# A change to a kernel

A Trainium2 kernel in Tile. Each change is traced through the code before it is run; then its result is given, and at the end why.

## The inputs

From the reference program:

~~~python
D_MODEL = 2048
BATCH = 1
SEQ = 256
DEPTH = 1
DEC_BATCH = 8
DEC_SEQ = 8
PAST_LEN = 1024
PAGE_SIZE = 128
D_CONV = D_MODEL // 2
CONV_WIDTH = 3
HEAD_DIM = 64
N_HEADS = (D_MODEL // 2) // HEAD_DIM
N_KV_HEADS = N_HEADS // 4
GROUP = N_HEADS // N_KV_HEADS
D_ATTN = N_HEADS * HEAD_DIM
D_KV = N_KV_HEADS * HEAD_DIM
WINDOW = 128
NUM_BUCKETS = 32
MAX_DISTANCE = 128
D_FF = -(-8 * D_MODEL // (3 * 256)) * 256
EPS = 1e-6
SPLIT_SIZES = (D_CONV, D_CONV, D_CONV, D_ATTN, D_KV, D_KV, D_MODEL, D_MODEL)
D_IN_PROJ = 3 * D_CONV + D_ATTN + 2 * D_KV + 2 * D_MODEL
kernel_name = 'hybrid_shortconv_swa_sink_decoder_step'
_drawn_inputs = setup_inputs
def setup_inputs(seed: int = 0) -> dict:
    key = jax.random.key(seed)
    ks = jax.random.split(key, 20)
    f32 = jnp.float32
    wc = min(WINDOW, PAST_LEN)
    def nrm(k, shape, scale):
        return jax.random.normal(k, shape, f32) * scale
    return {
        'x_prompt': nrm(ks[0], (BATCH, SEQ, D_MODEL), 1.0),
        'x_sample': nrm(ks[1], (DEC_BATCH, DEC_SEQ, D_MODEL), 1.0),
        'cache_k': nrm(ks[2], (DEPTH, DEC_BATCH, wc, N_KV_HEADS, HEAD_DIM), 1.0),
        'cache_v': nrm(ks[3], (DEPTH, DEC_BATCH, wc, N_KV_HEADS, HEAD_DIM), 1.0),
        'state_conv': nrm(ks[4], (DEPTH, DEC_BATCH, CONV_WIDTH - 1, D_CONV), 1.0),
        'rel_bias': nrm(ks[5], (NUM_BUCKETS, N_HEADS), 0.5),
        'w_in': nrm(ks[6], (DEPTH, D_MODEL, D_IN_PROJ), D_MODEL ** -0.5),
        'w_conv': nrm(ks[7], (DEPTH, CONV_WIDTH, D_CONV), CONV_WIDTH ** -0.5),
        'w_conv_out': nrm(ks[8], (DEPTH, D_CONV, D_MODEL), D_CONV ** -0.5),
        'sinks': nrm(ks[9], (DEPTH, N_HEADS), 0.5),
        'w_attn_out': nrm(ks[10], (DEPTH, D_ATTN, D_MODEL), D_ATTN ** -0.5),
        'w_o': nrm(ks[11], (DEPTH, D_MODEL, D_MODEL), D_MODEL ** -0.5),
        'g_mix': 1.0 + nrm(ks[12], (DEPTH, D_MODEL), 0.02),
        'g_ffn': 1.0 + nrm(ks[13], (DEPTH, D_MODEL), 0.02),
        'w_gate': nrm(ks[14], (DEPTH, D_MODEL, D_FF), D_MODEL ** -0.5),
        'w_up': nrm(ks[15], (DEPTH, D_MODEL, D_FF), D_MODEL ** -0.5),
        'w_down': nrm(ks[16], (DEPTH, D_FF, D_MODEL), D_FF ** -0.5),
        'g_final': 1.0 + nrm(ks[17], (D_MODEL,), 0.02),
    }
def setup_inputs(seed=0):
    import zlib
    import numpy as np
    out = dict(_drawn_inputs(seed))
    spreads = {}
    factors = {'sinks': 8.0, 'g_ffn': 4.149, 'g_final': 2.825}
    for name, (base, spread) in spreads.items():
        noise = np.random.default_rng([zlib.crc32(name.encode()), seed]).standard_normal(out[name].shape)
        drawn = base * np.exp(spread * noise) if base else spread * noise
        out[name] = __import__('jax').numpy.asarray(drawn.astype(out[name].dtype))
    for name, factor in factors.items():
        out[name] = (out[name] * factor).astype(out[name].dtype)
    return out
~~~

## The kernel

This version passes the check below.

~~~python
import math
from contextlib import ExitStack
import concourse.bass as bass
import concourse.tile as tile
from concourse import mybir
from concourse._compat import with_exitstack
F32 = mybir.dt.float32
F32R = mybir.dt.float32r
AF = mybir.ActivationFunctionType
ALU = mybir.AluOpType
AX = mybir.AxisListType
PSUM = bass.MemoryType.PSUM
D = 2048
TP, NB, TS = 256, 8, 8
T = TP + NB * TS
DC = 1024
NH, NKV, HD, GRP = 16, 4, 64, 4
DKV = NKV * HD
WIN = 128
NBK = 32
FF = 5632
EPS = 1e-6
NEG = -1.0e30
P = 128
KC = D // P
CW = 256
KT = 4
O_B, O_C, O_H, O_Q = 0, DC, 2 * DC, 3 * DC
O_K = O_Q + NH * HD
O_V = O_K + DKV
O_GC = O_V + DKV
O_GA = O_GC + D
EL = 384
TOK = [(0, 128), (128, 128), (256, 64)]
@with_exitstack
def hybrid_layer(ctx: ExitStack, tc: tile.TileContext, a: dict, o: list):
    nc = tc.nc
    y_p, y_s, nk_p, nv_p, ncv_p, nk_s, nv_s, ncv_s = o
    w_in = a["w_in"][0]
    w_co = a["w_conv_out"][0]
    w_ao = a["w_attn_out"][0]
    w_o = a["w_o"][0]
    w_g = a["w_gate"][0]
    w_u = a["w_up"][0]
    w_d = a["w_down"][0]
    cst = ctx.enter_context(tc.tile_pool(name="cst", bufs=1))
    wp = ctx.enter_context(tc.tile_pool(name="wp", bufs=3))
    wk = ctx.enter_context(tc.tile_pool(name="wk", bufs=2))
    acc = ctx.enter_context(tc.tile_pool(name="acc", bufs=4, space=PSUM))
    aux = ctx.enter_context(tc.tile_pool(name="aux", bufs=4, space=PSUM))
    dr = ctx.enter_context(tc.tile_pool(name="dr", bufs=1, space=bass.MemoryType.DRAM))
    def ps_acc(name):
        return acc.tile([P, 512], F32, tag="acc", name=name)
    def ps_aux(name):
        return aux.tile([P, 512], F32, tag="aux", name=name)
    uid = [0]
    def u(s):
        uid[0] += 1
        return f"{s}_{uid[0]}"
    def after(*marks):
        es = ExitStack()
        for m in marks:
            es.enter_context(tc.issue_after(m.ins))
        return es
    UL = TP + 2 + NB * (TS + 2)
    def tmp(tag, name):
        return wk.tile([P, UL], F32, tag=tag, name=u(name))
    def raw_tile():
        return wp.tile([P, KT, CW], F32, tag="wraw", name=u("wraw"), bufs=4)
    def part_tiles():
        hi = wp.tile([P, KT, CW], F32R, tag="whi", name=u("whi"), bufs=3)
        lo = wp.tile([P, KT, CW], F32R, tag="wlo", name=u("wlo"), bufs=3)
        return hi, lo
    def split_to(hi, lo, src):
        last["hi"] = nc.scalar.activation(hi, src, AF.Copy)
        last["lo"] = nc.vector.tensor_sub(lo, src, hi.bitcast(F32))
    def load_cols(w, k0, n, c0, behind=()):
        raw = raw_tile()
        nc.sync.dma_start(
            raw[:, :n, :],
            w[k0 * P:(k0 + n) * P, c0:c0 + CW].rearrange("(k p) n -> p k n", p=P),
        )
        hi, lo = part_tiles()
        with after(*behind):
            split_to(hi[:, :n, :], lo[:, :n, :], raw[:, :n, :])
        return hi, lo
    side_work = [None]
    pending = []
    last = {}
    def tick():
        if side_work[0] is not None:
            with after(*last.values()):
                next(side_work[0], None)
    def product(load, nk, xh, xl, name, tiles=None, loaded=None, before=None, late=None):
        ps = [ps_acc(u(name)) for _ in range(2)]
        k0 = 0
        for n in tiles or [min(KT, nk - k) for k in range(0, nk, KT)]:
            hi, lo = load(k0, n)
            if loaded:
                loaded()
            order = [(k, c) for k in range(n) for c in range(2)]
            if k0 + n == nk:
                order.sort(key=lambda kc: kc[1])
            for k, c in order:
                kc = k0 + k
                if before and c == 0:
                    before(kc)
                if late and k0 + n == nk and (k, c) == (2, 1):
                    late(ps)
                for i, (w, x) in enumerate(((hi, xh), (hi, xl), (lo, xh))):
                    last["mm"] = nc.tensor.matmul(
                        ps[c][:, :T], w[:, k, c * P:(c + 1) * P], x(kc),
                        start=(kc == 0 and i == 0), stop=(kc == nk - 1 and i == 2),
                    )
            k0 += n
            while pending:
                with after(last["lo"]):
                    pending.pop(0)()
            tick()
        return ps
    def flip(ap):
        *rest, (step, n) = ap.ap
        return bass.AP(ap.tensor, ap.offset + (n - 1) * step, [*rest, (-step, n)])
    ident = cst.tile([P, P], F32, name="ident")
    nc.gpsimd.memset(ident, 0.0)
    ident_in = nc.gpsimd.affine_select(
        out=ident, in_=ident, compare_op=ALU.not_equal, fill=1.0, base=0, pattern=[[-1, P]],
        channel_multiplier=1,
    )
    ones = cst.tile([P, P], F32, name="ones")
    nc.vector.memset(ones, 1.0)
    busy = cst.tile([P, 512], mybir.dt.bfloat16, name="busy")
    nc.vector.memset(busy, 1.0)
    vecs = cst.tile([P, 56], F32, name="vecs")
    g_mix = vecs[:, 0:16]
    g_ffn = vecs[:, 16:32]
    wcv = vecs[:, 32:56]
    st_sb = cst.tile([P, 8, 2 * NB], F32, name="st_sb")
    sink_bc = cst.tile([P, NH], F32, name="sink_bc")
    nsink = cst.tile([P, NH], F32, name="nsink")
    sink_s = cst.tile([P, 1], F32, name="sink_s")
    bias_s = cst.tile([P, WIN + TS], F32, name="bias_s")
    blk = cst.tile([64, NB], F32, name="blk")
    rb = cst.tile([P, T], F32, name="rb")
    rbsq = cst.tile([P, T], F32, name="rbsq")
    rbq = cst.tile([P, T], F32, name="rbq")
    def rstd_of(ss, shape, name, pool, out=None):
        v = pool.tile(shape, F32, tag=f"rs_v{shape[1]}", name=u(name))
        nc.vector.tensor_scalar(v, ss, 1.0 / D, EPS, op0=ALU.mult, op1=ALU.add)
        return inv_root(v, shape, name, pool, out)
    def inv_root(v, shape, name, pool, out=None):
        s = pool.tile(shape, F32, tag=f"rs_s{shape[1]}", name=u(name))
        r = pool.tile(shape, F32, tag=f"rs_r{shape[1]}", name=u(name))
        last["root"] = nc.scalar.activation(s, v, AF.Sqrt)
        nc.vector.reciprocal(r, s)
        nc.vector.scalar_tensor_tensor(s, r, -0.5, r, op0=ALU.mult, op1=ALU.mult)
        nc.vector.tensor_mul(s, s, v)
        out = r if out is None else out
        last["inv"] = nc.vector.scalar_tensor_tensor(out, s, 1.5, r, op0=ALU.add, op1=ALU.mult)
        return out
    xp = ctx.enter_context(tc.tile_pool(name="xp", bufs=1))
    xh_t = xp.tile([P, KC, T], F32R, tag="xh", name="xh_t")
    xl_t = xp.tile([P, KC, T], F32R, tag="xl", name="xl_t")
    hT = xp.tile([P, KC, T], F32, name="hT")
    e_scr = dr.tile([NH, EL], F32, name="e_scr")
    def xh(kc):
        return xh_t[:, kc, :]
    def xl(kc):
        return xl_t[:, kc, :]
    def in_pair(c0, name, **kw):
        return product(lambda k0, n: load_cols(w_in, k0, n, c0), KC, xh, xl, name, **kw)
    zp = ExitStack()
    zz = zp.enter_context(tc.tile_pool(name="zz", bufs=1, side="right"))
    qs = zz.tile([P, 2, NB, GRP * TS], F32, name="qs")
    kT = zz.tile([P, 2, T], F32, name="kT")
    vT = zz.tile([P, 2, T], F32, name="vT")
    vn = [zz.tile([P, DKV], F32, name=f"vn{t}") for t in range(3)]
    sp = ExitStack()
    st = sp.enter_context(tc.tile_pool(name="st", bufs=1))
    vrow = st.tile([56, P], F32, name="vrow")
    xs = [st.tile([P, D], F32, name=f"x{t}") for t in range(3)]
    nc.vector.memset(xs[2][64:, :], 0.0)
    XB = [2, 2, 4, 4, 4]
    def x_load(i):
        cs = slice(sum(XB[:i]) * P, sum(XB[:i + 1]) * P)
        for t, (t0, tn) in enumerate(TOK):
            src = a["x_prompt"][0, t0:t0 + tn, :] if t < 2 else a["x_sample"].flatten_outer_dims()
            eng = nc.scalar if (i, t) in ((0, 1), (0, 2), (1, 2)) else nc.sync
            eng.dma_start(xs[t][:tn, cs], src[:, cs])
    nc.scalar.dma_start(vrow[0:16, :], a["g_mix"][0].rearrange("(k p) -> k p", p=P))
    x_load(0)
    wm = ps_aux("wm")
    for _ in range(9):
        nc.tensor.matmul(wm, busy[:, :P], busy, start=True, stop=True)
    pv = ps_aux("pv")
    nc.tensor.transpose(pv[:, 0:16], vrow[0:16, :], ident[:16, :16])
    vecs_in = nc.vector.tensor_copy(g_mix, pv[:, 0:16])
    mark = {}
    def x_prep(kc):
        pt = ps_aux(u("pt"))
        with after(*((last["mm"],) if kc > 1 else ())):
            for t in range(3):
                nc.tensor.transpose(pt[:, t * P:(t + 1) * P], xs[t][:, kc * P:(kc + 1) * P], ident)
        m1 = nc.scalar.activation(xh_t[:, kc, :], pt[:, :T], AF.Copy, scale=g_mix[:, kc:kc + 1])
        m2 = nc.vector.scalar_tensor_tensor(
            xl_t[:, kc, :], pt[:, :T], g_mix[:, kc:kc + 1], xh_t[:, kc, :].bitcast(F32),
            op0=ALU.mult, op1=ALU.subtract,
        )
        mark[kc] = (m1, m2)
        nc.vector.tensor_copy(hT[:, kc, :], pt[:, :T])
    CK = 2 * DKV
    def load_kv(k0, n):
        raw = wp.tile([P, KT // 2, CK], F32, tag="wraw", name=u("wraw"), bufs=4)
        nc.sync.dma_start(
            raw[:, :n, :], w_in[k0 * P:(k0 + n) * P, O_K:O_K + CK].rearrange("(k p) n -> p k n", p=P)
        )
        hi = wp.tile([P, KT // 2, CK], F32R, tag="whi", name=u("whi"), bufs=3)
        lo = wp.tile([P, KT // 2, CK], F32R, tag="wlo", name=u("wlo"), bufs=3)
        with after(*((vecs_in,) if k0 == 0 else mark[k0])):
            split_to(hi[:, :n, :], lo[:, :n, :], raw[:, :n, :])
        return hi, lo
    def kv_product(tiles, x_after):
        ps = [ps_acc(u("kv")) for _ in range(4)]
        x_prep(0)
        x_prep(1)
        k0 = 0
        for i, n in enumerate(tiles):
            hi, lo = load_kv(k0, n)
            for b in x_after.get(i, ()):
                x_load(b)
            order = [(k, c) for k in range(n) for c in range(4)]
            if k0 + n == KC:
                order.sort(key=lambda kc: kc[1])
            for k, c in order:
                kc = k0 + k
                if k0 + n == KC and (k, c) == (0, 2):
                    tick()
                if c == 3 and kc + 2 < KC:
                    x_prep(kc + 2)
                for m, (w, x) in enumerate(((hi, xh), (hi, xl), (lo, xh))):
                    with after(*((mark["prb"],) if k0 + n == KC and c == 3 else ())):
                        last["mm"] = nc.tensor.matmul(
                            ps[c][:, :T], w[:, k, c * P:(c + 1) * P], x(kc),
                            start=(kc == 0 and m == 0), stop=(kc == KC - 1 and m == 2),
                        )
            k0 += n
            if k0 < KC:
                tick()
        return ps
    srow = st.tile([2 * NB, DC], F32, name="srow")
    rel = st.tile([NBK, NH], F32, name="rel")
    oh = st.tile([NBK, WIN], F32, name="oh")
    sk = a["sinks"]
    gate = st.tile([P, 1], F32, name="gate")
    def small_loads():
        behind = nc.gpsimd.tensor_copy(gate, xh_t[:, 3, 0:1].bitcast(F32))
        with after(behind):
            nc.gpsimd.dma_start(rel, a["rel_bias"])
            nc.gpsimd.dma_start(oh, a["c_onehot"])
            nc.gpsimd.dma_start(sink_bc, sk[0].partition_broadcast(P))
            nc.gpsimd.dma_start(sink_s, bass.AP(sk.tensor, sk.offset, [[1, NH], [0, TS], [1, 1]]))
            nc.gpsimd.dma_start(vrow[16:32, :], a["g_ffn"][0].rearrange("(k p) -> k p", p=P))
            nc.gpsimd.dma_start(vrow[32:56, :], a["w_conv"][0].rearrange("j (c p) -> (j c) p", p=P))
            nc.gpsimd.dma_start(srow, a["state_conv"][0].rearrange("b j d -> (b j) d"))
            nc.gpsimd.dma_start(blk, a["c_block"])
    ss = st.tile([P, 3, 4], F32, name="ss")
    nc.vector.memset(ss, 0.5)
    def squares(h):
        for t, (t0, tn) in enumerate(TOK):
            junk = wk.tile([P, 512], F32, tag="junk", name=u("junk"), bufs=1)
            nc.scalar.activation(
                junk[:tn, :], xs[t][:tn, h * 512:(h + 1) * 512], AF.Square, accum_out=ss[:tn, t, h:h + 1]
            )
    def start_rest():
        yield
        small_loads()
        yield
        squares(0)
        yield
        yield
        squares(1)
        pw = ps_aux("pw")
        nc.tensor.transpose(pw[:, 0:56], vrow, ident[:56, :56])
        nc.vector.tensor_copy(vecs[:, 16:56], pw[:, 16:56])
        yield
        squares(2)
        nc.vector.tensor_scalar(nsink, sink_bc, -1.0, None, op0=ALU.mult)
        pe_ = ps_aux("pe_")
        nc.tensor.matmul(pe_[:NH, :WIN], rel, oh, start=True, stop=True)
        e_sb = st.tile([NH, EL], F32, name="e_sb")
        nc.vector.memset(e_sb, NEG)
        nc.vector.tensor_copy(e_sb[:, WIN - 1:2 * WIN - 1], pe_[:NH, :WIN])
        nc.gpsimd.dma_start(e_scr, e_sb)
        yield
        squares(3)
        s3 = st.tile([P, 3], F32, name="s3")
        nc.vector.tensor_reduce(s3, ss, axis=AX.X, op=ALU.add)
        pst = ps_aux("pst")
        for c in range(8):
            nc.tensor.transpose(
                pst[:, c * 16:(c + 1) * 16], srow[:, c * P:(c + 1) * P], ident[:16, :16]
            )
        nc.vector.tensor_copy(st_sb.rearrange("p c s -> p (c s)"), pst[:, 0:128])
        nc.gpsimd.dma_start(
            bias_s, bass.AP(e_scr.tensor, e_scr.offset + WIN - TS, [[EL, NH], [1, TS], [1, WIN + TS]])
        )
        yield
        r3 = rstd_of(s3, [P, 3], "r3", st)
        yield
        prb = ps_aux("prb")
        mark["rb"] = prb
        for t, (t0, tn) in enumerate(TOK):
            dg = st.tile([P, P], F32, name=f"dg{t}")
            nc.vector.tensor_scalar(dg[:tn, :tn], ident[:tn, :tn], r3[:tn, t:t + 1], None, op0=ALU.mult)
            mark["prb"] = nc.tensor.matmul(
                prb[:, t0:t0 + tn], ones[:tn, :], dg[:tn, :tn], start=True, stop=True
            )
    side_work[0] = start_rest()
    ps_kv = kv_product([1, 1] + [2] * 7, {0: (1,), 2: (2,), 3: (3,), 4: (4,)})
    for _ in side_work[0]:
        pass
    nc.vector.tensor_copy(rb, mark["rb"][:, :T])
    for c in range(2):
        nc.vector.tensor_mul(kT[:, c, :], ps_kv[c][:, :T], rb)
    for c in range(2):
        nc.vector.tensor_mul(vT[:, c, :], ps_kv[2 + c][:, :T], rb)
    nc.vector.tensor_scalar(rbq, rb, HD ** -0.5, None, op0=ALU.mult)
    nc.vector.tensor_mul(rbsq, rb, rb)
    sp.close()
    yp = ExitStack()
    yy = yp.enter_context(tc.tile_pool(name="yy", bufs=1))
    cv_h = yy.tile([P, 8, T], F32R, name="cv_h")
    cv_l = yy.tile([P, 8, T], F32R, name="cv_l")
    at_h = yy.tile([P, 8, T], F32R, name="at_h")
    at_l = yy.tile([P, 8, T], F32R, name="at_l")
    g18 = yy.tile([P, 8, 2 + 2 * NB], F32, name="g18")
    pr_p = ExitStack()
    pr = pr_p.enter_context(tc.tile_pool(name="pr", bufs=1, side="right"))
    k2h = pr.tile([P, NKV, TP], F32R, name="k2h")
    k2l = pr.tile([P, NKV, TP], F32R, name="k2l")
    def q2(ch, par):
        return (at_h, at_l)[par][:, ch, 0:TP]
    def kv_natural(t):
        t0, tn = TOK[t]
        pk = ps_aux(u("pk"))
        for j in range(2):
            nc.tensor.transpose(pk[:tn, j * P:(j + 1) * P], vT[:, j, t0:t0 + tn], ident)
        if t > 0:
            for j in range(2):
                nc.tensor.transpose(pk[:tn, 256 + j * P:256 + (j + 1) * P], kT[:, j, t0:t0 + tn], ident)
        nc.vector.tensor_copy(vn[t][:tn, :], pk[:tn, 0:DKV])
        if t > 0:
            kn = zz.tile([P, DKV], F32, tag="kn", name=u("kn"), bufs=2)
            nc.vector.tensor_copy(kn[:tn, :], pk[:tn, 256:512])
            if t == 1:
                nc.gpsimd.dma_start(nk_p[0, 0].rearrange("t h d -> t (h d)"), kn)
                nc.gpsimd.dma_start(nv_p[0, 0].rearrange("t h d -> t (h d)"), vn[1])
            else:
                for dst, s in ((nk_s, kn), (nv_s, vn[2])):
                    nc.gpsimd.dma_start(
                        dst[0, :, WIN - TS:WIN].rearrange("b t h d -> b t (h d)"), s[:tn, :]
                    )
    def cache_shift():
        for dst, s in ((nk_s, a["cache_k"]), (nv_s, a["cache_v"])):
            with after(mark["q"]):
                nc.sync.dma_start(
                    dst[0, :, 0:WIN - TS].rearrange("b t h d -> b (t h d)"),
                    s[0, :, TS:WIN].rearrange("b t h d -> b (t h d)"),
                )
    PARTS = ((0, 0, WIN), (1, WIN, 3 * WIN))
    def bias_load(kv, gp):
        bias = pr.tile([P, 2, 2 * WIN], F32, tag="bias", name=u("bias"), bufs=2)
        nc.gpsimd.dma_start(
            bias,
            bass.AP(
                e_scr.tensor, e_scr.offset + (kv * GRP + gp * 2) * EL, [[1, P], [EL, 2], [1, 2 * WIN]]
            ),
        )
        return bias
    def prompt_scores(kv, gp, bias):
        j, par = kv // 2, kv % 2
        s = pr.tile([P, 2, 3 * WIN], F32, tag="s", name=u("s"), bufs=3)
        ps1, ps0 = ps_aux(u("ps1")), ps_aux(u("ps0"))
        for gi in range(2):
            q = q2(j * 4 + gp * 2 + gi, par)
            for m, k in enumerate((k2h, k2l)):
                nc.tensor.matmul(
                    ps1[:, gi * 256:(gi + 1) * 256], q[:, WIN:2 * WIN], k[:, kv, 0:2 * WIN],
                    start=(m == 0), stop=(m == 1),
                )
            for m, k in enumerate((k2h, k2l)):
                nc.tensor.matmul(
                    ps0[:, gi * WIN:(gi + 1) * WIN], q[:, 0:WIN], k[:, kv, 0:WIN],
                    start=(m == 0), stop=(m == 1),
                )
        nc.vector.tensor_add(
            s[:, :, WIN:3 * WIN], ps1.rearrange("p (g k) -> p g k", g=2), flip(bias)
        )
        nc.vector.tensor_add(
            s[:, :, 0:WIN], ps0[:, 0:2 * WIN].rearrange("p (g k) -> p g k", g=2), flip(bias[:, :, 0:WIN])
        )
        return s
    def prompt_softmax(kv, gp, s):
        h0 = kv * GRP + gp * 2
        mx = wk.tile([P, 2, 2], F32, tag="mx", name=u("mx"))
        den = wk.tile([P, 2, 2], F32, tag="den", name=u("den"))
        es = wk.tile([P, 2, 2], F32, tag="es", name=u("es"))
        for i, k0, k1 in PARTS:
            nc.vector.tensor_reduce(mx[:, i, :], s[:, :, k0:k1], axis=AX.X, op=ALU.max)
        nc.vector.scalar_tensor_tensor(
            mx, mx, -1.0, nsink[:, h0:h0 + 2].unsqueeze(1).to_broadcast([P, 2, 2]),
            op0=ALU.mult, op1=ALU.min,
        )
        nc.vector.tensor_add(es, sink_bc[:, h0:h0 + 2].unsqueeze(1).to_broadcast([P, 2, 2]), mx)
        for i, k0, k1 in PARTS:
            for gi in range(2):
                nc.scalar.activation(
                    s[:, gi, k0:k1], s[:, gi, k0:k1], AF.Exp, bias=mx[:, i, gi:gi + 1],
                    accum_out=den[:, i, gi:gi + 1],
                )
        nc.scalar.activation(es, es, AF.Exp)
        return den, es
    def prompt_norm(s, den, es):
        nc.vector.tensor_add(den, den, es)
        nc.vector.reciprocal(den, den)
        for i, k0, k1 in PARTS:
            for gi in range(2):
                nc.vector.tensor_scalar(
                    s[:, gi, k0:k1], s[:, gi, k0:k1], den[:, i, gi:gi + 1], None, op0=ALU.mult
                )
    def prompt_pt(s):
        pt = pr.tile([P, 3, 2 * WIN], F32, tag="pT", name=u("pT"), bufs=4)
        pa, pb = ps_aux(u("pp")), ps_aux(u("pp"))
        for gi in range(2):
            for kb in range(3):
                o0 = (kb % 2) * 256 + gi * WIN
                nc.tensor.transpose(
                    (pa if kb < 2 else pb)[:, o0:o0 + WIN], s[:, gi, kb * WIN:(kb + 1) * WIN], ident
                )
        nc.scalar.activation(pt[:, 0:2, :], pa.rearrange("p (b q) -> p b q", b=2), AF.Copy)
        nc.vector.tensor_copy(pt[:, 2, :], pb[:, 0:256])
        return pt
    def prompt_pv(j, gp, pts):
        po = ps_aux(u("po"))
        steps = ((0, 0, 0, True, True), (1, 0, 1, True, False), (1, 1, 2, False, True))
        for b, t, kb, st_, sp_ in steps:
            for par in range(2):
                kv = j * 2 + par
                nc.tensor.matmul(
                    po[par * 64:(par + 1) * 64, b * 256:(b + 1) * 256],
                    vn[t][:, kv * HD:(kv + 1) * HD], pts[par][:, kb, :], start=st_, stop=sp_,
                )
        src = po.rearrange("p (b g q) -> p g b q", b=2, g=2)
        ch = j * 4 + gp * 2
        dh = at_h[:, ch:ch + 2, 0:TP].rearrange("p g (b q) -> p g b q", b=2)
        dl = at_l[:, ch:ch + 2, 0:TP].rearrange("p g (b q) -> p g b q", b=2)
        nc.scalar.activation(dh, src, AF.Copy)
        nc.vector.tensor_sub(dl, src, dh.bitcast(F32))
    def prompt_attention():
        units = [(j * 2 + par, gp) for j in range(2) for gp in range(2) for par in range(2)]
        bias, sc, sm, pts = {}, {}, {}, {}
        bias[0] = bias_load(*units[0])
        for i in range(len(units) + 3):
            if i < len(units):
                if i + 1 < len(units):
                    bias[i + 1] = bias_load(*units[i + 1])
                sc[i] = prompt_scores(*units[i], bias.pop(i))
                yield
                sm[i] = prompt_softmax(*units[i], sc[i])
            if i >= 3 and (i - 3) % 4 == 3:
                for n in (i - 5, i - 3):
                    kv, gp = units[n]
                    prompt_pv(kv // 2, gp, (pts.pop(n - 1), pts.pop(n)))
            if 0 <= i - 2 < len(units):
                pts[i - 2] = prompt_pt(sc.pop(i - 2))
            yield
            if 0 <= i - 1 < len(units):
                prompt_norm(sc[i - 1], *sm.pop(i - 1))
            if i >= len(units):
                yield
    W2 = WIN + TS
    def sample_attention(sm):
        def keys(b):
            ck = sm.tile([P, DKV], F32, tag="ckv", name=u("ck"), bufs=8)
            nc.gpsimd.dma_start(ck, a["cache_k"][0, b].rearrange("t h d -> t (h d)"))
            return ck
        def keys_t(b, ck):
            kf = sm.tile([P, 2, W2], F32, tag="kf", name=u("kf"), bufs=4)
            pk = ps_aux(u("pck"))
            for j in range(2):
                nc.tensor.transpose(pk[:, j * P:(j + 1) * P], ck[:, j * P:(j + 1) * P], ident)
            nc.scalar.activation(kf[:, :, 0:WIN], pk[:, 0:256].rearrange("p (j k) -> p j k", j=2), AF.Copy)
            nc.scalar.activation(kf[:, :, WIN:W2], kT[:, :, TP + b * TS:TP + (b + 1) * TS], AF.Copy)
            return kf
        s = sm.tile([P, NB, W2], F32, name="s_s")
        cks = {b: keys(b) for b in range(NB)}
        yield
        kfs = {}
        for base in range(0, NB + 3, 3):
            if base > 0:
                ps = ps_aux(u("pss"))
                for b in range(base - 3, min(base, NB)):
                    kf = kfs.pop(b)
                    o0 = (b - base + 3) * W2
                    for kv in range(NKV):
                        j, par = kv // 2, kv % 2
                        rows = slice(par * 64, par * 64 + 64)
                        nc.tensor.matmul(
                            ps[kv * 32:(kv + 1) * 32, o0:o0 + W2], qs[rows, j, b, :], kf[rows, j, :],
                            start=True, stop=True,
                        )
                n = min(base, NB) - base + 3
                nc.vector.tensor_add(
                    s[:, base - 3:base - 3 + n, :], ps[:, 0:n * W2].rearrange("p (b k) -> p b k", b=n),
                    flip(bias_s).unsqueeze(1).to_broadcast([P, n, W2]),
                )
            for b in range(base, min(base + 3, NB)):
                kfs[b] = keys_t(b, cks.pop(b))
            yield
            yield
        def vals(b):
            cv = sm.tile([P, DKV], F32, tag="ckv", name=u("cv"), bufs=8)
            nc.gpsimd.dma_start(cv, a["cache_v"][0, b].rearrange("t h d -> t (h d)"))
            return cv
        cvs = {b: vals(b) for b in range(NB)}
        mx = wk.tile([P, NB], F32, tag="smx", name="smx")
        den = wk.tile([P, NB], F32, tag="sden", name="sden")
        es = wk.tile([P, NB], F32, tag="ses", name="ses")
        nc.vector.tensor_reduce(mx, s, axis=AX.X, op=ALU.max)
        nc.vector.tensor_scalar(mx, mx, sink_s, -1.0, op0=ALU.max, op1=ALU.mult)
        nc.vector.tensor_scalar(es, mx, sink_s, None, op0=ALU.add)
        yield
        for b in range(NB):
            nc.scalar.activation(
                s[:, b, :], s[:, b, :], AF.Exp, bias=mx[:, b:b + 1], accum_out=den[:, b:b + 1]
            )
        nc.scalar.activation(es, es, AF.Exp)
        yield
        nc.vector.tensor_add(den, den, es)
        nc.vector.reciprocal(den, den)
        for b in range(NB):
            nc.vector.tensor_scalar(s[:, b, :], s[:, b, :], den[:, b:b + 1], None, op0=ALU.mult)
        pn = sm.tile([P, NB, TS], F32, name="pnew")
        nc.vector.tensor_copy(pn, s[:, :, WIN:W2])
        yield
        ptw = sm.tile([P, NB * P], F32, name="ptw")
        for h in range(2):
            pp = ps_aux(u("spp"))
            for i in range(4):
                nc.tensor.transpose(pp[:, i * P:(i + 1) * P], s[:, h * 4 + i, 0:WIN], ident)
            nc.scalar.activation(ptw[:, h * 512:(h + 1) * 512], pp, AF.Copy)
        pp = ps_aux(u("spn"))
        nc.tensor.transpose(pp[:64, 0:P], pn.rearrange("p b k -> p (b k)"), ident)
        pns = sm.tile([64, P], F32, name="pns")
        nc.vector.tensor_copy(pns, pp[:64, 0:P])
        ptn = sm.tile([64, NB, P], F32, name="ptn")
        nc.vector.tensor_tensor(
            ptn, pns.unsqueeze(1).to_broadcast([64, NB, P]), blk.unsqueeze(2).to_broadcast([64, NB, P]),
            op=ALU.mult,
        )
        yield
        yield
        pos = [ps_aux(u("spo")) for _ in range(2)]
        for j in range(2):
            for par in range(2):
                kv = j * 2 + par
                nc.tensor.matmul(
                    pos[j][par * 64:(par + 1) * 64, 0:256].rearrange("p (b r) -> p b r", b=NB),
                    vn[2][:64, kv * HD:(kv + 1) * HD], ptn[:, :, kv * 32:(kv + 1) * 32],
                    start=True, stop=False,
                )
        for b in range(NB):
            cv = cvs.pop(b)
            for j in range(2):
                for par in range(2):
                    kv = j * 2 + par
                    nc.tensor.matmul(
                        pos[j][par * 64:(par + 1) * 64, b * 32:(b + 1) * 32],
                        cv[:, kv * HD:(kv + 1) * HD], ptw[:, b * P + kv * 32:b * P + (kv + 1) * 32],
                        start=False, stop=(b == NB - 1),
                    )
            if b % 4 == 3:
                yield
        for j in range(2):
            src = pos[j][:, 0:256].rearrange("p (b g t) -> p g b t", b=NB, g=GRP)
            dh = at_h[:, j * 4:j * 4 + 4, TP:T].rearrange("p g (b t) -> p g b t", b=NB)
            dl = at_l[:, j * 4:j * 4 + 4, TP:T].rearrange("p g (b t) -> p g b t", b=NB)
            nc.scalar.activation(dh, src, AF.Copy)
            nc.vector.tensor_sub(dl, src, dh.bitcast(F32))
        yield
    def keys_twice():
        for kv in range(NKV):
            j, r0 = kv // 2, kv % 2 * 64
            src = kT[r0:r0 + 64, j, 0:TP]
            for o0 in (r0, 64 - r0):
                nc.scalar.activation(k2h[o0:o0 + 64, kv, :], src, AF.Copy)
            for o0 in (r0, 64 - r0):
                nc.vector.tensor_sub(k2l[o0:o0 + 64, kv, :], src, k2h[r0:r0 + 64, kv, :].bitcast(F32))
            yield
    def kv_work():
        for t in range(3):
            kv_natural(t)
            yield
        cache_shift()
        yield
        yield from keys_twice()
    def attention():
        yield from prompt_attention()
        pr_p.close()
        with tc.tile_pool(name="sm", bufs=1, side="right") as sm:
            yield from sample_attention(sm)
    def load_q(j, gp):
        def load(k0, n):
            raw = raw_tile()
            for two in range(2):
                c0 = O_Q + j * 512 + two * 256 + gp * P
                mark["q"] = nc.sync.dma_start(
                    raw[:, :n, two * P:(two + 1) * P],
                    w_in[k0 * P:(k0 + n) * P, c0:c0 + P].rearrange("(k p) n -> p k n", p=P),
                )
            hi, lo = part_tiles()
            for g in range(2):
                src = raw[:, :n, :].rearrange("p k (two g d) -> p k two g d", two=2, g=2)[:, :, :, g]
                dst = [
                    w[:, :n, g * P:(g + 1) * P].rearrange("p k (two d) -> p k two d", two=2) for w in (hi, lo)
                ]
                split_to(dst[0], dst[1], src)
            return hi, lo
        return load
    def q_out(j, gp, ps):
        for c in range(2):
            g = gp * 2 + c
            t = tmp("ta", "qt")[:, :TP]
            nc.vector.tensor_mul(t, ps[c][:, :TP], rbq[:, :TP])
            for par in range(2):
                r0, o0 = par * 64, 64 - par * 64
                q = q2(j * 4 + g, par)
                nc.scalar.activation(q[r0:r0 + 64], t[r0:r0 + 64], AF.Copy)
                nc.vector.tensor_sub(q[o0:o0 + 64], t[r0:r0 + 64], q[r0:r0 + 64].bitcast(F32))
            nc.vector.tensor_mul(
                qs[:, j, :, g * TS:(g + 1) * TS], ps[c][:, TP:T].rearrange("p (b t) -> p b t", b=NB),
                rbq[:, TP:T].rearrange("p (b t) -> p b t", b=NB),
            )
    side_work[0] = kv_work()
    for j in range(2):
        for gp in range(2):
            ps = product(load_q(j, gp), KC, xh, xl, "q")
            pending.append(lambda j=j, gp=gp, ps=ps: q_out(j, gp, ps))
    side_work[0] = attention()
    for cp in range(4):
        c_sb = []
        ps = in_pair(O_C + cp * CW, "C")
        for c in range(2):
            t = tmp("ta", "csb")
            nc.vector.tensor_mul(t[:, :T], ps[c][:, :T], rbsq)
            c_sb.append(t)
        ps = in_pair(O_H + cp * CW, "H")
        conv = []
        for c in range(2):
            ch = cp * 2 + c
            ue = tmp("tb", "ue")
            us = ue[:, TP + 2:UL].rearrange("p (b t) -> p b t", b=NB)
            nc.gpsimd.memset(ue[:, 0:2], 0.0)
            nc.gpsimd.tensor_copy(us[:, :, 0:2], st_sb[:, ch, :].rearrange("p (b j) -> p b j", b=NB))
            nc.vector.tensor_mul(ue[:, 2:TP + 2], ps[c][:, :TP], c_sb[c][:, :TP])
            nc.vector.tensor_mul(
                us[:, :, 2:], ps[c][:, TP:T].rearrange("p (b t) -> p b t", b=NB),
                c_sb[c][:, TP:T].rearrange("p (b t) -> p b t", b=NB),
            )
            nc.gpsimd.tensor_copy(g18[:, ch, 0:2], ue[:, TP:TP + 2])
            nc.gpsimd.tensor_copy(g18[:, ch, 2:].rearrange("p (b j) -> p b j", b=NB), us[:, :, TS:])
            cv = tmp("tc", "cv")
            n = UL - 2
            nc.scalar.activation(cv[:, :n], ue[:, 0:n], AF.Copy, scale=wcv[:, ch:ch + 1])
            for jj in (1, 2):
                nc.vector.scalar_tensor_tensor(
                    cv[:, :n], ue[:, jj:jj + n], wcv[:, jj * 8 + ch:jj * 8 + ch + 1], cv[:, :n],
                    op0=ALU.mult, op1=ALU.add,
                )
            cs = cv[:, TP + 2:UL].rearrange("p (b t) -> p b t", b=NB)[:, :, 0:TS]
            nc.gpsimd.tensor_tensor(cv[:, :TP], cv[:, :TP], rb[:, :TP], op=ALU.mult)
            nc.gpsimd.tensor_tensor(cs, cs, rb[:, TP:T].rearrange("p (b t) -> p b t", b=NB), op=ALU.mult)
            conv.append((cv, cs))
        ps = in_pair(O_B + cp * CW, "B")
        for c in range(2):
            ch = cp * 2 + c
            cv, cs = conv[c]
            t = tmp("td", "bc")
            nc.vector.tensor_mul(t[:, :TP], ps[c][:, :TP], cv[:, :TP])
            nc.vector.tensor_mul(
                t[:, TP:T].rearrange("p (b t) -> p b t", b=NB),
                ps[c][:, TP:T].rearrange("p (b t) -> p b t", b=NB), cs,
            )
            split_to(cv_h[:, ch, :], cv_l[:, ch, :], t[:, :T])
    left = sum(1 for _ in side_work[0])
    assert left == 0, left
    side_work[0] = None
    zp.close()
    mp_ = ExitStack()
    mm = mp_.enter_context(tc.tile_pool(name="mm", bufs=1, side="right"))
    m_h = mm.tile([P, KC, T], F32R, name="m_h")
    m_l = mm.tile([P, KC, T], F32R, name="m_l")
    n18 = mm.tile([2 + 2 * NB, DC], F32, name="n18")
    def conv_state():
        for h in range(2):
            pg = ps_aux(u("pg"))
            for i in range(4):
                nc.tensor.transpose(pg[:18, i * P:(i + 1) * P], g18[:, h * 4 + i, :], ident)
            nc.vector.tensor_copy(n18[:, h * 512:(h + 1) * 512], pg[:18, :])
            yield
        nc.gpsimd.dma_start(ncv_p[0, 0], n18[0:2, :])
        nc.gpsimd.dma_start(ncv_s[0].rearrange("b j d -> (b j) d"), n18[2:18, :])
        yield
    side_work[0] = conv_state()
    def load_ao(c0):
        def load(k0, n):
            j = k0 // KT
            raw = raw_tile()
            for par in range(2):
                r0 = (2 * j + par) * GRP * HD
                nc.sync.dma_start(
                    raw[par * 64:(par + 1) * 64, :, :],
                    w_ao[r0:r0 + GRP * HD, c0:c0 + CW].rearrange("(g d) n -> d g n", d=HD),
                )
            hi, lo = part_tiles()
            split_to(hi, lo, raw)
            return hi, lo
        return load
    for mp in range(8):
        c0 = mp * CW
        sg = {}
        for nm, off, tag in (("gc", O_GC, "ta"), ("ga", O_GA, "tb")):
            ps = in_pair(off + c0, nm)
            for c in range(2):
                t = tmp(tag, nm)[:, :T]
                nc.vector.tensor_mul(t, ps[c][:, :T], rb)
                nc.scalar.activation(t, t, AF.Sigmoid)
                sg[nm, c] = t
        ps = product(
            lambda k0, n: load_cols(w_co, k0, n, c0), 8,
            lambda k: cv_h[:, k, :], lambda k: cv_l[:, k, :], "yc",
        )
        for c in range(2):
            nc.vector.tensor_mul(sg["gc", c], ps[c][:, :T], sg["gc", c])
        ps = product(
            load_ao(c0), 8, lambda k: at_h[:, k, :], lambda k: at_l[:, k, :], "ya",
        )
        for c in range(2):
            t = sg["ga", c]
            nc.vector.tensor_mul(t, ps[c][:, :T], t)
            nc.vector.tensor_add(t, t, sg["gc", c])
            split_to(m_h[:, mp * 2 + c, :], m_l[:, mp * 2 + c, :], t)
    yp.close()
    hp = ctx.enter_context(tc.tile_pool(name="hp", bufs=1))
    hacc = hp.tile([P, T], F32, name="hacc")
    rb2 = hp.tile([P, T], F32, name="rb2")
    hh_t = xp.tile([P, KC, T], F32R, tag="xh", name="hh_t")
    hl_t = xp.tile([P, KC, T], F32R, tag="xl", name="hl_t")
    for mp in range(8):
        c0 = mp * CW
        ps = product(
            lambda k0, n: load_cols(w_o, k0, n, c0), KC,
            lambda k: m_h[:, k, :], lambda k: m_l[:, k, :], "wo",
        )
        for c in range(2):
            k = mp * 2 + c
            nc.vector.tensor_add(hT[:, k, :], ps[c][:, :T], hT[:, k, :])
            nc.scalar.activation(hh_t[:, k, :], hT[:, k, :], AF.Copy, scale=g_ffn[:, k:k + 1])
            nc.vector.scalar_tensor_tensor(
                hl_t[:, k, :], hT[:, k, :], g_ffn[:, k:k + 1], hh_t[:, k, :].bitcast(F32),
                op0=ALU.mult, op1=ALU.subtract,
            )
            if k == 0:
                nc.gpsimd.tensor_tensor(hacc, hT[:, k, :], hT[:, k, :], op=ALU.mult)
            else:
                t = tmp("tc", "sq")[:, :T]
                nc.gpsimd.tensor_tensor(t, hT[:, k, :], hT[:, k, :], op=ALU.mult)
                nc.gpsimd.tensor_tensor(hacc, hacc, t, op=ALU.add)
    mp_.close()
    fp = ctx.enter_context(tc.tile_pool(name="fp", bufs=1))
    op = ctx.enter_context(tc.tile_pool(name="op", bufs=1))
    FH = (24, 20)
    for half in range(2):
        f0 = 0 if half == 0 else FH[0]
        nf = FH[half]
        a_t = fp.tile([P, nf, 2 * T + half * TS * NB], F32R, tag="at", name=u("a_t"))
        a_h, a_l = a_t[:, :, 0:T], a_t[:, :, T + half * TS * NB:]
        for fpair in range(nf // 2):
            c0 = (f0 + fpair * 2) * P
            psg = product(
                lambda k0, n: load_cols(w_g, k0, n, c0), KC,
                lambda k: hh_t[:, k, :], lambda k: hl_t[:, k, :], "fg",
            )
            if half == 0 and fpair == 0:
                pss = ps_aux("pss2")
                nc.tensor.matmul(pss[:, :T], ones, hacc, start=True, stop=True)
                rstd_of(pss[:, :T], [P, T], "r2", hp, out=rb2)
            gs = []
            for c in range(2):
                t, t2 = tmp("ta", "gs")[:, :T], tmp("tb", "sg")[:, :T]
                nc.vector.tensor_mul(t, psg[c][:, :T], rb2)
                last["sig"] = nc.scalar.activation(t2, t, AF.Sigmoid)
                nc.vector.tensor_mul(t, t, t2)
                nc.vector.tensor_mul(t, t, rb2)
                gs.append(t)
            psu = product(
                lambda k0, n: load_cols(w_u, k0, n, c0), KC,
                lambda k: hh_t[:, k, :], lambda k: hl_t[:, k, :], "fu",
            )
            for c in range(2):
                nc.vector.tensor_mul(gs[c], psu[c][:, :T], gs[c])
                f = fpair * 2 + c
                split_to(a_h[:, f, :], a_l[:, f, :], gs[c])
                if half == 1:
                    nc.vector.tensor_sub(
                        a_t[:, f, T:T + TS * NB], gs[c][:, TP:T], a_h[:, f, TP:T].bitcast(F32)
                    )
        if half == 1:
            ya = xp.tile([P, 2, D], F32, tag="xh", name="ya")
            yb = xp.tile([P, 2 * D + DC], F32, tag="xl", name="yb")
            y_sb = [ya[:, 0, :], ya[:, 1, :], yb[:, 0:D]]
            gfb = yb[:, D:2 * D]
            yo = yb[64:P, 2 * D:]
            nc.gpsimd.dma_start(gfb, a["g_final"].partition_broadcast(P))
            NSQ = KC - 1
            ssf = op.tile([P, 3, NSQ], F32, name="ssf")
            nc.vector.memset(ssf, 1.0)
            def row_squares(t, i, src):
                tn, n = TOK[t][1], src.shape[-1]
                jk = tmp("td", "jk")
                nc.scalar.activation(jk[:tn, :n], src, AF.Square, accum_out=ssf[:tn, t, i:i + 1])
            def to_rows(k):
                pt = ps_aux(u("fa"))
                dst = [pt[:tn, t * P:(t + 1) * P] for t, (t0, tn) in enumerate(TOK)]
                for t, (t0, tn) in enumerate(TOK):
                    nc.tensor.transpose(dst[t], hT[:, k, t0:t0 + tn], ident)
                return dst
            warm = op.tile([P, 1], F32, name="warm")
            with after(last["sig"]):
                nc.scalar.activation(warm, ones[:, 0:1], AF.Sqrt)
            def rows_so_far():
                for k in (KC - 2, KC - 1):
                    for t, src in enumerate(to_rows(k)):
                        nc.vector.tensor_copy(y_sb[t][:TOK[t][1], k * P:(k + 1) * P], src)
        for mp in range(8 if half == 0 else 7):
            c0 = mp * CW
            ps = product(
                lambda k0, n: load_cols(w_d, f0 + k0, n, c0), nf,
                lambda k: a_h[:, k, :], lambda k: a_l[:, k, :], "dn",
            )
            for c in range(2):
                k = mp * 2 + c
                nc.vector.tensor_add(hT[:, k, :], hT[:, k, :], ps[c][:, :T])
            if half == 1:
                pc = [to_rows(mp * 2 + c) for c in range(2)]
                for c in range(2):
                    k = mp * 2 + c
                    ks = slice(k * P, (k + 1) * P)
                    for t in range(3):
                        row_squares(t, k, pc[c][t])
                    for t, (t0, tn) in enumerate(TOK):
                        nc.vector.tensor_mul(y_sb[t][:tn, ks], pc[c][t], gfb[:tn, ks])
                if mp == 0:
                    rows_so_far()
    nf = FH[1]
    e0 = (KC - 2) * P
    es = slice(e0, D)
    s14 = op.tile([P, 3], F32, name="s14")
    nc.vector.tensor_reduce(s14, ssf[:, :, 0:NSQ - 1], axis=AX.X, op=ALU.add)
    nc.vector.tensor_scalar(s14, s14, 1.0 / D, EPS, op0=ALU.mult, op1=ALU.add)
    held = []
    for j in range(nf // KT):
        raw = raw_tile()
        nc.sync.dma_start(
            raw, w_d[(FH[0] + j * KT) * P:(FH[0] + (j + 1) * KT) * P, es].rearrange("(k p) n -> p k n", p=P)
        )
        if j < 2:
            hi = op.tile([P, KT, CW], F32R, name=f"ehi{j}")
            lo = op.tile([P, KT, CW], F32R, name=f"elo{j}")
        else:
            hi, lo = part_tiles()
        split_to(hi, lo, raw)
        held.append((hi, lo))
    def row_product(t):
        ps = ps_acc(u("dr"))
        t0, tn = TOK[t]
        for k in range(nf):
            wh, wl = (w[:, k % KT, :] for w in held[k // KT])
            if t < 2:
                xhk, xlk = a_h[:, k, t0:t0 + tn], a_l[:, k, t0:t0 + tn]
                ms = ((xhk, wh), (xlk, wh), (xhk, wl))
            else:
                both = a_t[:, k, t0:t0 + 2 * tn]
                ms = ((both, wh), (both, wl))
            for m, (x, w) in enumerate(ms):
                nc.tensor.matmul(
                    ps[:, :CW], x, w, start=(k == 0 and m == 0), stop=(k == nf - 1 and m == len(ms) - 1)
                )
        return ps
    def finish_row(t, ps):
        tn = TOK[t][1]
        y = y_sb[t][:tn, es]
        nc.vector.tensor_add(y, ps[:tn, :CW], y)
        if t == 2:
            nc.vector.tensor_add(y, ps[tn:2 * tn, :CW], y)
        row_squares(t, NSQ - 1, y)
        v = op.tile([P, 1], F32, name=u("vf"))
        nc.vector.scalar_tensor_tensor(
            v, ssf[:, t, NSQ - 1:NSQ], 1.0 / D, s14[:, t:t + 1], op0=ALU.mult, op1=ALU.add
        )
        return inv_root(v, [P, 1], "rf", op)
    for t in range(3):
        tn = TOK[t][1]
        y = y_sb[t]
        r = finish_row(t, row_product(t))[:tn]
        gl = gfb[:tn, es]
        if t < 2:
            out = y_p[0, t * P:(t + 1) * P, :]
            nc.scalar.activation(y[:, 0:DC], y[:, 0:DC], AF.Copy, scale=r)
            nc.vector.tensor_scalar(y[:, DC:e0], y[:, DC:e0], r, None, op0=ALU.mult)
            nc.vector.scalar_tensor_tensor(y[:, es], y[:, es], r, gl, op0=ALU.mult, op1=ALU.mult)
            nc.sync.dma_start(out[:, 0:DC], y[:, 0:DC])
            nc.sync.dma_start(out[:, DC:D], y[:, DC:D])
        else:
            out = y_s.flatten_outer_dims()
            nc.scalar.activation(yo[:, 0:e0 - DC], y[:tn, DC:e0], AF.Copy, scale=r)
            h = DC // 2
            nc.vector.tensor_scalar(y[:tn, 0:h], y[:tn, 0:h], r, None, op0=ALU.mult)
            nc.sync.dma_start(out[:, 0:h], y[:tn, 0:h])
            nc.vector.scalar_tensor_tensor(yo[:, e0 - DC:], y[:tn, es], r, gl, op0=ALU.mult, op1=ALU.mult)
            nc.scalar.dma_start(out[:, DC:D], yo)
            nc.vector.tensor_scalar(y[:tn, h:DC], y[:tn, h:DC], r, None, op0=ALU.mult)
            nc.sync.dma_start(out[:, h:DC], y[:tn, h:DC])
_INS = ['x_prompt', 'x_sample', 'cache_k', 'cache_v', 'state_conv', 'rel_bias', 'w_in', 'w_conv',
        'w_conv_out', 'sinks', 'w_attn_out', 'w_o', 'g_mix', 'g_ffn', 'w_gate', 'w_up', 'w_down', 'g_final']
_OUTS = [(1, TP, D), (NB, TS, D), (1, 1, WIN, NKV, HD), (1, 1, WIN, NKV, HD), (1, 1, 2, DC),
         (1, NB, WIN, NKV, HD), (1, NB, WIN, NKV, HD), (1, NB, 2, DC)]
def _bucket(dist):
    half = NBK // 2
    if dist < half:
        return dist
    return min(half + int(math.log(dist / half) / math.log(WIN / half) * (NBK - half)), NBK - 1)
def kernel(**inputs):
    import numpy as _np
    import concourse.bacc as _bacc
    import concourse.tile as _tile
    from concourse import mybir as _mybir
    from concourse.bass_utils import run_bass_kernel_spmd as _run
    onehot = _np.zeros((NBK, WIN), _np.float32)
    for c in range(WIN):
        onehot[_bucket(c), c] = 1.0
    block = _np.zeros((64, NB), _np.float32)
    for r in range(64):
        block[r, r // TS] = 1.0
    nc = _bacc.Bacc("TRN2", target_bir_lowering=False, num_devices=1)
    arrays, args, outs = {}, {}, []
    for name, v in [(n, inputs[n]) for n in _INS] + [("c_onehot", onehot), ("c_block", block)]:
        v = _np.ascontiguousarray(v)
        arrays[f"in_{name}_dram"] = v
        args[name] = nc.dram_tensor(f"in_{name}_dram", v.shape, _mybir.dt.from_np(v.dtype), kind="ExternalInput").ap()
    for i, shape in enumerate(_OUTS):
        outs.append(nc.dram_tensor(f"out_{i}_dram", shape, F32, kind="ExternalOutput").ap())
    with _tile.TileContext(nc) as tc:
        hybrid_layer(tc, args, outs)
    r = _run(nc, [arrays], core_ids=[0])
    return tuple(r.results[0][f"out_{i}_dram"] for i in range(len(_OUTS)))
~~~

## The check

Each version is built for the chip and then run in the instruction-level simulator with its race detector on. The run must end, and the outputs must be finite and agree with the reference within bounds. A version can fail by a data race, a semaphore race, a deadlock, NaN or inf, wrong values, a read of memory that it has not written, or a refusal by the build. The simulator fills memory that was never written with NaN and refuses most reads of bytes that still belong to an earlier tile. Tile gives a tile its slot at its first write; tiles of one tag take their slots in the order in which the code first writes them, while other ready work may be reordered; a deadlock over slots is found when the kernel is built.

## Change 1, to the kernel above

~~~diff
--- before.py
+++ after.py
@@ -817,10 +817,9 @@
                     )
         if half == 1:
             ya = xp.tile([P, 2, D], F32, tag="xh", name="ya")
-            yb = xp.tile([P, 2 * D + DC], F32, tag="xl", name="yb")
-            y_sb = [ya[:, 0, :], ya[:, 1, :], yb[:, 0:D]]
-            gfb = yb[:, D:2 * D]
-            yo = yb[64:P, 2 * D:]
+            yb = xp.tile([P, 2, D], F32, tag="xl", name="yb")
+            y_sb = [ya[:, 0, :], ya[:, 1, :], yb[:, 0, :]]
+            gfb = yb[:, 1, :]
             nc.gpsimd.dma_start(gfb, a["g_final"].partition_broadcast(P))
             NSQ = KC - 1
             ssf = op.tile([P, 3, NSQ], F32, name="ssf")
@@ -838,10 +837,6 @@
             warm = op.tile([P, 1], F32, name="warm")
             with after(last["sig"]):
                 nc.scalar.activation(warm, ones[:, 0:1], AF.Sqrt)
-            def rows_so_far():
-                for k in (KC - 2, KC - 1):
-                    for t, src in enumerate(to_rows(k)):
-                        nc.vector.tensor_copy(y_sb[t][:TOK[t][1], k * P:(k + 1) * P], src)
         for mp in range(8 if half == 0 else 7):
             c0 = mp * CW
             ps = product(
@@ -860,8 +855,6 @@
                         row_squares(t, k, pc[c][t])
                     for t, (t0, tn) in enumerate(TOK):
                         nc.vector.tensor_mul(y_sb[t][:tn, ks], pc[c][t], gfb[:tn, ks])
-                if mp == 0:
-                    rows_so_far()
     nf = FH[1]
     e0 = (KC - 2) * P
     es = slice(e0, D)
@@ -884,6 +877,16 @@
     def row_product(t):
         ps = ps_acc(u("dr"))
         t0, tn = TOK[t]
+        for c in range(2):
+            res = hT[:, KC - 2 + c, t0:t0 + tn]
+            if t < 2:
+                nc.tensor.matmul(
+                    ps[:, c * P:(c + 1) * P], res, ident, start=c == 0, stop=False, is_transpose=True
+                )
+            else:
+                pt = ps_aux(u("fa"))
+                nc.tensor.transpose(pt[:tn, 0:P], res, ident)
+                nc.vector.tensor_copy(y_sb[t][:tn, e0 + c * P:e0 + (c + 1) * P], pt[:tn, 0:P])
         for k in range(nf):
             wh, wl = (w[:, k % KT, :] for w in held[k // KT])
             if t < 2:
@@ -894,43 +897,40 @@
                 ms = ((both, wh), (both, wl))
             for m, (x, w) in enumerate(ms):
                 nc.tensor.matmul(
-                    ps[:, :CW], x, w, start=(k == 0 and m == 0), stop=(k == nf - 1 and m == len(ms) - 1)
+                    ps[:, :CW], x, w, start=(t == 2 and k == 0 and m == 0),
+                    stop=(k == nf - 1 and m == len(ms) - 1),
                 )
         return ps
     def finish_row(t, ps):
         tn = TOK[t][1]
-        y = y_sb[t][:tn, es]
-        nc.vector.tensor_add(y, ps[:tn, :CW], y)
+        y = ps[:tn, :CW]
         if t == 2:
+            y = y_sb[t][:tn, es]
+            nc.vector.tensor_add(y, ps[:tn, :CW], y)
             nc.vector.tensor_add(y, ps[tn:2 * tn, :CW], y)
         row_squares(t, NSQ - 1, y)
         v = op.tile([P, 1], F32, name=u("vf"))
         nc.vector.scalar_tensor_tensor(
             v, ssf[:, t, NSQ - 1:NSQ], 1.0 / D, s14[:, t:t + 1], op0=ALU.mult, op1=ALU.add
         )
-        return inv_root(v, [P, 1], "rf", op)
-    for t in range(3):
+        return y, inv_root(v, [P, 1], "rf", op)
+    gl = gfb[:, es]
+    for t in (0, 2, 1):
         tn = TOK[t][1]
-        y = y_sb[t]
-        r = finish_row(t, row_product(t))[:tn]
-        gl = gfb[:tn, es]
-        if t < 2:
-            out = y_p[0, t * P:(t + 1) * P, :]
-            nc.scalar.activation(y[:, 0:DC], y[:, 0:DC], AF.Copy, scale=r)
-            nc.vector.tensor_scalar(y[:, DC:e0], y[:, DC:e0], r, None, op0=ALU.mult)
-            nc.vector.scalar_tensor_tensor(y[:, es], y[:, es], r, gl, op0=ALU.mult, op1=ALU.mult)
-            nc.sync.dma_start(out[:, 0:DC], y[:, 0:DC])
-            nc.sync.dma_start(out[:, DC:D], y[:, DC:D])
-        else:
-            out = y_s.flatten_outer_dims()
-            nc.scalar.activation(yo[:, 0:e0 - DC], y[:tn, DC:e0], AF.Copy, scale=r)
-            h = DC // 2
-            nc.vector.tensor_scalar(y[:tn, 0:h], y[:tn, 0:h], r, None, op0=ALU.mult)
-            nc.sync.dma_start(out[:, 0:h], y[:tn, 0:h])
-            nc.vector.scalar_tensor_tensor(yo[:, e0 - DC:], y[:tn, es], r, gl, op0=ALU.mult, op1=ALU.mult)
-            nc.scalar.dma_start(out[:, DC:D], yo)
-            nc.vector.tensor_scalar(y[:tn, h:DC], y[:tn, h:DC], r, None, op0=ALU.mult)
-            nc.sync.dma_start(out[:, h:DC], y[:tn, h:DC])
+        y = y_sb[t][:tn]
+        yl, r = finish_row(t, row_product(t))
+        r = r[:tn]
+        out = y_p[0, t * P:(t + 1) * P, :] if t < 2 else y_s.flatten_outer_dims()
+        a0 = 1024 if t < 1 else 256
+        b0 = 1024
+        nc.vector.tensor_scalar(y[:, 0:a0], y[:, 0:a0], r, None, op0=ALU.mult)
+        nc.scalar.activation(y[:, b0:e0], y[:, b0:e0], AF.Copy, scale=r)
+        nc.sync.dma_start(out[:, 0:a0], y[:, 0:a0])
+        if a0 < b0:
+            nc.vector.tensor_scalar(y[:, a0:b0], y[:, a0:b0], r, None, op0=ALU.mult)
+            nc.sync.dma_start(out[:, a0:b0], y[:, a0:b0])
+        nc.vector.scalar_tensor_tensor(y[:, es], yl, r, gl[:tn], op0=ALU.mult, op1=ALU.mult)
+        nc.sync.dma_start(out[:, b0:D], y[:, b0:D])
 _INS = ['x_prompt', 'x_sample', 'cache_k', 'cache_v', 'state_conv', 'rel_bias', 'w_in', 'w_conv',
         'w_conv_out', 'sinks', 'w_attn_out', 'w_o', 'g_mix', 'g_ffn', 'w_gate', 'w_up', 'w_down', 'g_final']
 _OUTS = [(1, TP, D), (NB, TS, D), (1, 1, WIN, NKV, HD), (1, 1, WIN, NKV, HD), (1, 1, 2, DC),
~~~

### Trace

1. The hunks, in order.
   - `yb` becomes `[P, 2, D]` under tag `xl`. `y_sb[2]` and `gfb` are its two halves, and `yo` goes.
   - `rows_so_far` and its call at `mp == 0` go.
   - `row_product` gains two transposes per row tile. For t<2 they go into `ps` (tag `acc`); for t=2 they go through `aux` into `y_sb[2]`.
   - `start` on the products becomes true only for t=2.
   - `finish_row` uses PSUM directly for t<2 and returns `y` with the root.
   - The tail runs in order 0, 2, 1 with new column cuts a0 and b0.

2. Space and slots for `yb`. It takes 2·2048·4 = 16384 bytes per partition. The old form took 5120·4 = 20480, and the `xl` slot is set by the largest tile, 16·320·4 = 20480. It fits, and the slot does not grow. Its first write is still the `gfb` DMA, whose slot wait is on `hl_t`'s last readers, the "fu" products of half 1, all traced earlier. The DMA fills all 128 rows × 2048 columns of `yb[:, 1, :]`.

3. Removed names. `yo` was read only in the old else branch, and `rows_so_far` was called only at `mp == 0`. Both uses are gone.

4. Does any reader now meet columns 1792:2048 of `y_sb` unwritten?
   - With KC=16, e0 = 14·128 = 1792. The loop `range(7)` writes columns 0:1792 through `tensor_mul(y_sb[t][:tn, ks], ...)`.
   - For t<2, `finish_row` sets `y = ps[:tn, :CW]`, so the add that read `y_sb` is not executed. The first touch of `y[:, es]` is the output of `scalar_tensor_tensor(y[:, es], yl, r, gl[:tn])`.
   - For t=2, `nc.vector.tensor_copy(y_sb[t][:tn, e0 + c * P:...], pt[:tn, 0:P])` writes 1792:1920 and 1920:2048 on rows 0–63, before `finish_row` adds to them.
   - Every column is written before it is read.

5. Is the residual the right one? `res = hT[:, KC - 2 + c, t0:t0 + tn]` takes chunks 14 and 15. Half 0 adds its down product for mp 0..7, including these. Half 1 stops at mp=6, chunk 13, so they lack only the 20-chunk product formed here. The reference value is residual plus product, and both appear once.

6. PSUM bits for t=0, the main suspicion.
   - c=0: `start=c == 0` is true. Output is [128,128], columns 0:128 of the bank. The Trainium skill's PSUM page states that a first-matmul flag clears the bits of the whole 2 KiB bank in each quadrant written; 128 output partitions cover four quadrants. Columns 0:128 are written and their bits set.
   - c=1: start false, columns 128:256. Their bits were just cleared, so it overwrites and sets them.
   - k=0, m=0: start false over columns 0:256. All bits are set, so all products add. The last, k=19, m=2, has stop.
   - Does a transpose set the bits at all? The same page says a bf16- or fp8-output transpose did not set them in tests, but an fp32 transpose did. It also says 1- and 2-byte transposes never accumulate and always clear. `hT`, `ident` and `ps` are all F32, so neither exception applies. A c=1 transpose that cleared the bank would have dropped the first residual; the 4-byte element excludes that case.

7. Could c=1 be issued ahead of c=0? Their columns are disjoint, but both lie in one tile and bank. Tile records two TensorE accesses in one bank as queue order, and matmuls start and complete in program order by the TensorE page. Both use full 128-row operands, so no differing row tiles arise. The following products overlap both outputs, so they come after.

8. Operands of the added matmul. lhsT is [128 features, 128 tokens], rhs is `ident` [128,128], and the output is [128 tokens, 128 features]. That is `in.T @ identity`, the transpose's formula, with fp32 in and out. The builder's lines for `is_transpose=True` together with `start`/`stop` are not printed; that remains unseen.

9. t=2 product. `start=(t == 2 and k == 0 and m == 0)` is true once, so the stale bank is cleared. `both` spans columns 256:384 of a 704-wide `a_t`: high parts 256:320 and low 320:384, as before. Output rows 0:64 and 64:128 are added to `y` in turn. The residual arrives through `pt[:64, 0:128]`, twice, in `aux`.

10. PSUM reads by two engines for t<2. ScalarE `row_squares` reads `ps`, and VectorE `scalar_tensor_tensor` reads it later. The second needs `r`, which needs `v`, which needs `ssf[:, t, 14]`, the accumulator of that ScalarE instruction. The chain of true dependencies separates them. The VectorE instruction has one PSUM tensor (`yl`), one SBUF tensor (`gl`) and a [P,1] scalar; one PSUM tensor input is legal. `jk` is [P, 338] and needs 256 columns.

11. Squares and norm. `ssf` column 14 gets the last 256 columns' sum, `s14` sums columns 0..13 (`0:NSQ - 1`, with NSQ=15) over chunks 0..13, and `1.0 / D` scales column 14. For t=2 rows 64–127 stay at the memset 1.0, so `inv_root` on [P,1] is finite there; `r[:tn]` is used.

12. Slots of the tail. Tags `rs_s1` and `rs_r1` have one buffer. The t=0 uses of `r` all precede the t=2 `inv_root` in the code, then t=1 likewise. `acc` has 4 slots and needs three "dr" tiles; t=0's is freed by the final multiply, which waits for no later tile. `aux` frees each `fa` at its copy. No ring of waits forms.

13. Output cuts. t=0: a0=1024=b0, so 0:1024 and 1024:2048. t=2 and t=1: 0:256, 256:1024, 1024:2048. VectorE scales 0:a0 and a0:b0, ScalarE scales 1024:1792, and the final multiply gives 1792:2048; each column is scaled once. The last DMA reads 1024:2048 after both writers, which Tile tracks. `gl[:tn]` and `y` start at partition 0, so no quadrant mismatch arises.

14. Weighing. No printed line shows a fault. The riskiest new access is the products adding onto transposed residuals with no start flag; `start=c == 0` together with the fp32 transpose's bit setting closes it. What remains is an unseen builder or simulator rule for a transpose inside an accumulation group, which would show as wrong values or a refusal. The forecast is a pass.

Verdict before the run: it passes the check (chance of passing: 84 in 100).

### Result

The version passed the check.

## Why change 1 passed

A near version read memory that it had not written, or went out of bounds:

~~~text
RuntimeError: Attempt to read data for psum tensor dr_2029_16356 (id: 330) accessed memory that's potentially conflicting with
  - dn_1964_15885 (line 53, id: 322)
~~~

From that version to this one:

~~~diff
--- before.py
+++ after.py
@@ -879,8 +879,13 @@
         t0, tn = TOK[t]
         for c in range(2):
-            nc.tensor.matmul(
-                ps[:tn, c * P:(c + 1) * P], hT[:, KC - 2 + c, t0:t0 + tn], ident,
-                start=c == 0, stop=False, is_transpose=True,
-            )
+            res = hT[:, KC - 2 + c, t0:t0 + tn]
+            if t < 2:
+                nc.tensor.matmul(
+                    ps[:, c * P:(c + 1) * P], res, ident, start=c == 0, stop=False, is_transpose=True
+                )
+            else:
+                pt = ps_aux(u("fa"))
+                nc.tensor.transpose(pt[:tn, 0:P], res, ident)
+                nc.vector.tensor_copy(y_sb[t][:tn, e0 + c * P:e0 + (c + 1) * P], pt[:tn, 0:P])
         for k in range(nf):
             wh, wl = (w[:, k % KT, :] for w in held[k // KT])
@@ -892,5 +897,8 @@
                 ms = ((both, wh), (both, wl))
             for m, (x, w) in enumerate(ms):
-                nc.tensor.matmul(ps[:, :CW], x, w, start=False, stop=(k == nf - 1 and m == len(ms) - 1))
+                nc.tensor.matmul(
+                    ps[:, :CW], x, w, start=(t == 2 and k == 0 and m == 0),
+                    stop=(k == nf - 1 and m == len(ms) - 1),
+                )
         return ps
     def finish_row(t, ps):
@@ -899,5 +907,5 @@
         if t == 2:
             y = y_sb[t][:tn, es]
-            nc.vector.tensor_copy(y, ps[:tn, :CW])
+            nc.vector.tensor_add(y, ps[:tn, :CW], y)
             nc.vector.tensor_add(y, ps[tn:2 * tn, :CW], y)
         row_squares(t, NSQ - 1, y)
~~~

The easiest place to break is a `ps` tile whose products add without a start flag. By the PSUM skill page, a start matmul clears written bits only in its bank and the 32-partition quadrants it writes, and a matmul without it adds where a bit is still set.

For t<2 the residual transpose writes `ps[:, c * P:(c + 1) * P]`, 128 partitions and four quadrants. `start=c == 0` clears the whole bank there, the second transpose fills columns 128:256, and the products add over columns 0:256, all freshly written.

For t=2 there are only 64 tokens. The near version wrote `ps[:tn, c * P:(c + 1) * P]`, rows 0:64, then ran every product with `start=False`. `both = a_t[:, k, t0:t0 + 2 * tn]` has 128 columns, so those products also reach rows 64:128, where no start matmul had written. Those rows still held an earlier tile of the slot, and the message names `dr_2029_16356` conflicting with `dn_1964_15885`. The message does not give the row tile, but the diff leaves what t<2 executes unchanged and the repaired version passes, so the `dr` tile is the t=2 one.

Here t=2 takes its residual through `aux`, and `start=(t == 2 and k == 0 and m == 0)` makes its first product, over all 128 rows, the clearing one. No chip run of either is shown; by the page, stale bits would make the near version add old sums.

The trace in hindsight. The forecast was right. Steps 6 and 9 decided it: step 6 counts four quadrants under the t=0 start transpose, which has the same shape for t=1, and step 9 finds the single start flag of the t=2 product. Step 9 does not say why t=2 needs its own path: 64 written rows against 128 accumulated ones.



The result settles the doubt left in steps 8 and 14: build and simulator accept `is_transpose=True` opening an accumulation group in fp32. That doubt rested on builder lines not printed. Silicon behaviour is not settled by it.

To carry over. When an accumulation is seeded by a narrower transpose or matmul and the start flag is dropped from what follows, compare the partitions and columns that the start matmul writes with those of every later product, for each tile size, the short one included.
